# A change to a kernel

A Trainium2 kernel in Tile. Each change is traced through the code before it is run; then its result is given, and at the end why.

## The inputs

From the reference program:

~~~python
D_MODEL = 1024
BATCH = 1
SEQ = 2048
DEPTH = 1
HEAD_DIM = 64
RWKV_HEADS = 8
RWKV_WIDTH = RWKV_HEADS * HEAD_DIM
DECAY_LORA = 32
AAA_LORA = 32
ATTN_HEADS = 8
ATTN_WIDTH = ATTN_HEADS * HEAD_DIM
MIX_WIDTH = RWKV_WIDTH + ATTN_WIDTH
Q_RANK = 256
KV_RANK = 128
IDX_HEADS = 4
IDX_DIM = 64
TOPK_MAX = 256
Q_BLOCK = 128
NORM_EPS = 1e-6
LN_EPS = 1e-5
GN_EPS = 64e-5
SHIFT_SIZES = [RWKV_WIDTH, RWKV_WIDTH, RWKV_WIDTH, DECAY_LORA, AAA_LORA]
SHIFT_COLS = sum(SHIFT_SIZES)
IN_SIZES = [SHIFT_COLS, RWKV_WIDTH, Q_RANK, KV_RANK, IDX_DIM, IDX_HEADS, ATTN_WIDTH]
IN_COLS = sum(IN_SIZES)
SHIFT_SPLITS = np.cumsum(SHIFT_SIZES)[:-1].tolist()
IN_SPLITS = np.cumsum(IN_SIZES)[:-1].tolist()
kernel_name = "hymba_rwkv7_dsa_hybrid"
_drawn_inputs = setup_inputs
def setup_inputs(seed: int = 0) -> dict:
    key = jax.random.key(seed)
    ks = jax.random.split(key, 24)
    L = DEPTH
    f32 = jnp.float32
    nrm = lambda k, shape, scale: scale * jax.random.normal(k, shape, f32)
    gain = lambda k, shape: 1.0 + 0.05 * jax.random.normal(k, shape, f32)
    hd = (L, RWKV_HEADS, HEAD_DIM)
    return {
        "x": nrm(ks[0], (BATCH, SEQ, D_MODEL), 1.0),
        "norm_g": gain(ks[1], (L, D_MODEL)),
        "w_in": nrm(ks[2], (L, D_MODEL, IN_COLS), D_MODEL ** -0.5),
        "mu_shift": jax.random.uniform(ks[3], (L, SHIFT_COLS), f32),
        "w0": jax.random.uniform(ks[4], (L, RWKV_WIDTH), f32, -2.0, 2.0),
        "w_up": nrm(ks[5], (L, DECAY_LORA, RWKV_WIDTH), 0.5 * DECAY_LORA ** -0.5),
        "a0": nrm(ks[6], (L, RWKV_WIDTH), 0.5),
        "a_up": nrm(ks[7], (L, AAA_LORA, RWKV_WIDTH), 0.5 * AAA_LORA ** -0.5),
        "k_k": 0.85 + 0.05 * jax.random.normal(ks[8], hd, f32),
        "k_a": gain(ks[9], hd),
        "r_k": nrm(ks[10], hd, 0.1),
        "gn_g": gain(ks[11], hd),
        "gn_b": nrm(ks[12], hd, 0.02),
        "q_norm_g": gain(ks[13], (L, Q_RANK)),
        "kv_norm_g": gain(ks[14], (L, KV_RANK)),
        "w_uq": nrm(ks[15], (L, Q_RANK, ATTN_WIDTH), Q_RANK ** -0.5),
        "w_uk": nrm(ks[16], (L, ATTN_HEADS, KV_RANK, HEAD_DIM), KV_RANK ** -0.5),
        "w_uv": nrm(ks[17], (L, ATTN_HEADS, KV_RANK, HEAD_DIM), KV_RANK ** -0.5),
        "w_qidx": nrm(ks[18], (L, Q_RANK, IDX_HEADS * IDX_DIM), Q_RANK ** -0.5),
        "kidx_g": gain(ks[19], (L, IDX_DIM)),
        "kidx_b": nrm(ks[20], (L, IDX_DIM), 0.02),
        "w_out": nrm(ks[21], (L, MIX_WIDTH, D_MODEL), MIX_WIDTH ** -0.5),
        "final_g": gain(ks[22], (D_MODEL,)),
    }
def setup_inputs(seed=0):
    import zlib
    import numpy as np
    out = dict(_drawn_inputs(seed))
    spreads = {}
    factors = {'k_k': 200.0,
     'gn_g': 9.408,
     'gn_b': 24.479,
     'q_norm_g': 6.994,
     'kv_norm_g': 8.0,
     'kidx_g': 7.665,
     'kidx_b': 8.0,
     'w_up': 2.828,
     'k_a': 2.845,
     'r_k': 2.78}
    for name, (base, spread) in spreads.items():
        noise = np.random.default_rng([zlib.crc32(name.encode()), seed]).standard_normal(out[name].shape)
        drawn = base * np.exp(spread * noise) if base else spread * noise
        out[name] = __import__('jax').numpy.asarray(drawn.astype(out[name].dtype))
    for name, factor in factors.items():
        out[name] = (out[name] * factor).astype(out[name].dtype)
    return out
~~~

## The kernel

This version passes the check below. Parts that the changes do not touch are left out, as marked.

~~~python
from contextlib import ExitStack, contextmanager
import concourse.bass as bass
import concourse.tile as tile
from concourse import mybir
from concourse._compat import with_exitstack
F32 = mybir.dt.float32
F32R = mybir.dt.float32r
BF16 = mybir.dt.bfloat16
I32 = mybir.dt.int32
U16 = mybir.dt.uint16
F16 = mybir.dt.float16
AF = mybir.ActivationFunctionType
OP = mybir.AluOpType
AX = mybir.AxisListType
PSUM = bass.MemoryType.PSUM
T = 2048
D = 1024
NB = 16
NG = 4
KD = 8
HD = 64
NP = 4
TOPK = 256.0
BIG = 2.0 ** 100
STEPS = 12
LOW = -3.0e38
DEC = 0.6065306597126334
C_R, C_K, C_V, C_WD, C_GR, C_QD, C_KV, C_KI, C_WI, C_GA = (
    0, 512, 1024, 1536, 1600, 2112, 2368, 2496, 2560, 2564)
@with_exitstack
def kernel_body(ctx: ExitStack, tc: tile.TileContext, x, norm_g, w_in, mu_shift, w0, w_up, a0, a_up,
# ... lines 32 to 34 left out
    V, S, G, PE = nc.vector, nc.scalar, nc.gpsimd, nc.tensor
    dma = nc.sync.dma_start
    uid = [0]
    def nm(s):
        uid[0] += 1
        return f"{s}_{uid[0]}"
    consts = ctx.enter_context(tc.tile_pool(name="consts", bufs=1))
    def const(shape, dt, name):
        return consts.tile(shape, dt, name=name, tag=name)
    def dram(shape, dt, name):
        return tc.dram_tile(shape, dt, name=name)
# ... lines 46 to 56 left out
    def on_act(b):
        return b % 2 == 0
    ident = const([128, 128], F32, "ident")
    V.memset(ident, 1.0)
    G.affine_select(ident, ident, pattern=[[1, 128]], base=0, channel_multiplier=-1,
                    compare_op=OP.is_equal, fill=0.0)
# ... lines 63 to 72 left out
    def colvec(ap, n, name):
        t = const([128, n], F32, name)
        dma(t, ap.rearrange("(n p) -> p n", p=128))
        return t
# ... lines 77 to 102 left out
    def rpow(out_ap, in_ap):
        G.tensor_tensor(out_ap, in_ap, mhalf[:in_ap.shape[0], :in_ap.shape[-1]], op=OP.pow)
    def f32(ap):
        return ap.bitcast(F32)
    @contextmanager
    def later():
        old = tc.cur_priority
        tc.cur_priority = old + 1000000
        yield
        tc.cur_priority = old
    def pools(stack, name, side):
        return (stack.enter_context(tc.tile_pool(name=name, bufs=1, side=side, reuse_waits="tile")),
                stack.enter_context(tc.tile_pool(name=name + "p", bufs=1, side=side, space=PSUM, reuse_waits="tile")))
# ... lines 116 to 133 left out
    with tc.tile_pool(name="pB", bufs=1) as pb, tc.tile_pool(name="pBp", bufs=1, space=PSUM) as pbp:
        any_bad = pb.tile([128, 1], F32, name="any_bad", tag="any_bad")
        V.tensor_reduce(any_bad, bad, axis=AX.X, op=OP.max)
        rows = pbp.tile([1, 1], F32, name="rows", tag="rows")
        PE.matmul(rows, any_bad, ones1, start=True, stop=True)
        flag = pb.tile([1, 1], I32, name="flag", tag="flag")
        V.tensor_scalar(flag, rows, 0.5, None, op0=OP.is_gt)
# ... lines 141 to 143 left out
    if dbg:
        for n in dbg:
            v = locals().get(n)
            for i, t in enumerate(v if isinstance(v, list) else [v]):
# ... lines 148 to 151 left out
                o = nc.dram_tensor(f"dbg_{n}_{i}", list(t.shape), t.dtype, kind="ExternalOutput").ap()
                dma(o, t)
class NS:
    def __init__(self, d):
        self.__dict__.update(d)
def picker(e, tls, KI, wi_a, wi_s, fast):
    tc, dma, V, S, G, PE, f32, nm = e.tc, e.dma, e.V, e.S, e.G, e.PE, e.f32, e.nm
# ... lines 159 to 170 left out
        G.affine_select(cmask, cmask, pattern=[[-1, 128]], base=0, channel_multiplier=1,
                        compare_op=OP.is_ge, fill=LOW)
# ... lines 173 to 178 left out
    def queries(j):
# ... lines 180 to 186 left out
        for hp in range(2):
            pq = e.pss.tile([128, 2, 256], F32, name=nm("lg"), tag="lg", bufs=2)
# ... lines 189 to 199 left out
    def scores(b, qh, ql):
# ... lines 201 to 203 left out
        for c0 in range(0, n, 512):
            w = min(512, n - c0)
            wp = max(w, 256)
            for h in range(4):
                lg = e.pss.tile([128, 512], F32, name=nm("lg"), tag="lg", bufs=2)
# ... lines 209 to 223 left out
    def setup_fast():
        for i in range(STEPS + 1):
            V.memset(halves[:, i:i + 1], 0.5 ** (i + 1))
        V.memset(powers[:, 0:1], -1.0)
        V.memset(powers[:, 1:3], -2.0 / 3.0)
        for i in range(8):
            V.memset(iota8[:, i:i + 1], i + 1.0)
    def quick(b, xs, on_act):
        n = (b + 1) * 128
        TE = G if on_act else V
# ... lines 234 to 238 left out
        def col(i, w=1):
            return st[:, i:i + w]
# ... lines 241 to 245 left out
        V.tensor_reduce(col(0), vm, axis=AX.X, op=OP.min)
        V.tensor_reduce(col(1), vm, axis=AX.X, op=OP.max)
# ... lines 248 to 257 left out
        G.tensor_scalar(col(4, 2), col(2, 2) if on_act else col(0, 2), col(9), None, op0=OP.mult)
        G.tensor_tensor(col(4, 2), col(4, 2), col(6, 2), op=OP.mult)
# ... lines 260 to 279 left out
        V.max(out=col(32, 8), in_=xm[:, :n])
        G.tensor_scalar(col(28), col(27), -1.0, TOPK, op0=OP.mult, op1=OP.add)
        G.tensor_scalar(col(29), col(28), 8.0, None, op0=OP.min)
        V.scalar_tensor_tensor(col(40, 8), iota8, col(29), col(32, 8), op0=OP.is_equal, op1=OP.mult)
        V.tensor_reduce(col(30), col(40, 8), axis=AX.X, op=OP.add)
        th = col(30)
        V.tensor_scalar(col(40, 8), col(32, 8), th, 0.0, op0=OP.is_gt, op1=OP.add, accum_out=col(31))
        G.tensor_tensor(col(48), col(28), col(31), op=OP.subtract)
        G.tensor_scalar(col(49), col(48), -BIG, None, op0=OP.mult)
        G.tensor_scalar(col(50), col(48), 0.5, None, op0=OP.is_lt)
# ... lines 290 to 296 left out
    def exact(b, xs, on_act):
# ... lines 298 to 311 left out
        def col(i):
            return st[:, i:i + 1]
# ... lines 314 to 330 left out
        def rejected(cnt0, thr, res):
            c = st[:, cnt0:cnt0 + 16]
            if on_act:
                V.tensor_scalar(c, c, float(n), 0.5, op0=OP.add, op1=OP.mult)
            V.scalar_tensor_tensor(c, c, thr, c, op0=OP.is_lt, op1=OP.mult)
            V.tensor_reduce(col(res), c, axis=AX.X, op=OP.max)
# ... lines 337 to 341 left out
        V.scalar_tensor_tensor(low[:, :n], top[:, :n], col(34), low[:, :n], op0=OP.is_equal, op1=OP.mult)
        search(low, 16, 33, col(38) if on_act else col(37), 35)
        rejected(16, col(37), 39)
        V.tensor_tensor(col(40), col(39), col(37), op=OP.subtract)
        V.tensor_scalar(col(41), col(40), BIG, None, op0=OP.mult)
        ti = tls([128, 2], U16, "ti", 3)
        V.tensor_copy(ti[:, 1:2], col(34))
# ... lines 349 to 354 left out
        V.memset(col(42), 0.0)
        for i, c0 in enumerate(range(0, n, 512)):
            w = min(512, n - c0)
            xc = xs[:, c0:c0 + w]
# ... lines 359 to 369 left out
    def choose(js):
        for j in js:
            qh, ql = queries(j)
            for b in (2 * j, 2 * j + 1):
                xs = scores(b, qh, ql)
                with e.later():
                    (quick if fast else exact)(b, xs, e.on_act(b))
                yield
    def setup():
        setup_s()
        if fast:
            setup_fast()
    return setup, choose
def again(env):
    e = NS(env)
    with ExitStack() as st:
        e.ps_, e.pss = e.pools(st, "pS", "left")
        def tls(shape, dt, tag, bufs=1):
            return e.ps_.tile(shape, dt, name=e.nm(tag), tag=tag, bufs=bufs)
        KI = tls([128, T], F32R, "KI")
        e.G.dma_start(KI, e.d_ki)
        wi = tls([128, 2, NB, 4], F32, "wi")
        e.dma(wi, e.d_wi)
        setup, choose = picker(e, tls, KI, wi[:, 0], wi[:, 1], False)
        setup()
        for _ in choose(range(7, 0, -1)):
            pass
    with ExitStack() as st:
        env["pa"], env["ps"] = e.pools(st, "pT", "left")
        phase_t(env)
    with ExitStack() as st:
        env["pa"], env["ps"] = e.pools(st, "pW", "right")
        phase_w(env)
def phase_as(env):
    e = NS(env)
    nc, tc, pa, ps, dma, V, S, G, PE, f32, rpow, nm = (
        e.nc, e.tc, e.pa, e.ps, e.dma, e.V, e.S, e.G, e.PE, e.f32, e.rpow, e.nm)
    ident = e.ident
    def tl(shape, dt, tag, bufs=1):
        return pa.tile(shape, dt, name=nm(tag), tag=tag, bufs=bufs)
    def pst(shape, tag, bufs=1):
        return ps.tile(shape, F32, name=nm(tag), tag=tag, bufs=bufs)
    def t2(dt=F32):
        return tl([128, 512], dt, "t2", 6)
    def tls(shape, dt, tag, bufs=1):
        return e.ps_.tile(shape, dt, name=nm(tag), tag=tag, bufs=bufs)
    gb = tl([128, D], F32, "gb")
    dma(gb, bass.AP(tensor=e.norm_g.tensor, offset=e.norm_g.offset, ap=[[0, 128], [1, D]]))
    KI = tls([128, T], F32R, "KI")
    wi = tls([128, 2, NB, 4], F32, "wi")
    wi_a, wi_s = wi[:, 0], wi[:, 1]
    setup_s, choose = picker(e, tls, KI, wi_a, wi_s, True)
    carry = tl([128, 13], F32, "carry")
    V.memset(carry, 0.0)
    w2s = tl([128, 2, 512], F32R, "w2s")
    def lora_weights():
        raw = tl([128, KD, 128], F32, "wraw", 1).rearrange("p a b -> p (a b)").rearrange("p (a b) -> p a b", a=2)
        V.memset(raw, 0.0)
        for s in (0, 64):
            dma(raw[s:s + 32, 0, :], e.w_up[0])
            dma(raw[s + 32:s + 64, 1, :], e.a_up[0])
        S.activation(w2s, raw, AF.Copy)
        V.tensor_tensor(w2s[64:128], raw[64:128], f32(w2s)[64:128], op=OP.subtract)
    def load_w(cols, pad=False):
        raw = tl([128, KD, 128], F32, "wraw", 1)
        src = e.w_in[0].rearrange("(k p) c -> p k c", p=128)
        if pad:
            G.memset(raw, 0.0)
        for t0, s0, w in cols:
            dma(raw[:, :, t0:t0 + w], src[:, :, s0:s0 + w])
        wh = tl([128, KD, 128], F32R, "wh", 3)
        wl = tl([128, KD, 128], F32R, "wl", 3)
        S.activation(wh, raw, AF.Copy)
        V.tensor_tensor(wl, raw, f32(wh), op=OP.subtract)
        return wh, wl
    XH, XL = {}, {}
    def x_group(g):
# ... lines 447 to 449 left out
        for tb in range(4 * g, 4 * g + 4):
# ... lines 451 to 458 left out
            for hf in range(2):
                pt = pst([128, 4, 128], "tr", 2)
                for k in range(4):
                    kk = hf * 4 + k
                    PE.transpose(pt[:, k], xt[:, kk * 128:(kk + 1) * 128], ident)
                sl = (slice(None), slice(hf * 4, hf * 4 + 4), slice((tb % 4) * 128, (tb % 4) * 128 + 128))
                S.activation(xh[sl], pt, AF.Copy)
                V.tensor_tensor(xl[sl], pt, f32(xh)[sl], op=OP.subtract)
# ... lines 467 to 469 left out
    def x_again(g):
        XH[g] = tl([128, KD, 512], F32R, "xh", 2)
        XL[g] = tl([128, KD, 512], F32R, "xl", 2)
        G.dma_start(XH[g], e.d_x[g - 2][0])
        G.dma_start(XL[g], e.d_x[g - 2][1])
    def proj(w, g):
        wh, wl = w
        pm = pst([128, 512], "pm", 3)
        for k in range(KD):
            PE.matmul(pm, wh[:, k], XH[g][:, k], start=k == 0, stop=False)
            PE.matmul(pm, wh[:, k], XL[g][:, k], start=False, stop=False)
            PE.matmul(pm, wl[:, k], XH[g][:, k], start=False, stop=k == KD - 1)
        return pm
    def shift(pm, blk, mu, om):
        m1 = tl([128, 513], F32, "m1", 1)
        G.tensor_copy(m1[:, 0:1], carry[:, blk:blk + 1])
        S.activation(m1[:, 1:513], pm, AF.Copy, scale=mu)
        xs = t2()
        V.scalar_tensor_tensor(xs, pm, om, m1[:, 0:512], op0=OP.mult, op1=OP.add)
        G.tensor_copy(carry[:, blk:blk + 1], m1[:, 512:513])
        return xs
    def row_rsqrt(sqs, ncol, scale, eps, floor=None):
        sm = pst([128, 512], "sm", 1)
        rhs = e.ones1 if ncol == 1 else e.ones2
        for tb in range(4):
            for i, sq in enumerate(sqs):
                PE.matmul(sm[:, tb * ncol:(tb + 1) * ncol], sq[:, tb * 128:(tb + 1) * 128], rhs,
                          start=i == 0, stop=i == len(sqs) - 1)
        ss = tl([128, 16], F32, "ss", 2)
        n = 4 * ncol
        if floor is None:
            V.tensor_scalar(ss[:, :n], sm[:, :n], scale, eps, op0=OP.mult, op1=OP.add)
        else:
            V.tensor_scalar(ss[:, :n], sm[:, :n], floor, None, op0=OP.max)
        rs = tl([128, 16], F32, "rs", 2)
        rpow(rs[:, :n], ss[:, :n])
        return rs
    def row_spread(rs, ncol):
        pb = pst([128, 512], "tr", 2)
        w = 128 // ncol
        if ncol == 2:
            rx = t2()
            V.tensor_copy(rx.rearrange("p (a b) -> p a b", b=w), rs[:, :8, None].to_broadcast([128, 8, w]))
        for tb in range(4):
            src = rs[:, tb:tb + 1].to_broadcast([128, 128]) if ncol == 1 else rx[:, tb * 128:tb * 128 + 128]
            PE.transpose(pb[:, tb * 128:(tb + 1) * 128], src, ident)
        return pb
    def split_store(t, dst, sl):
        h = t2(F32R)
        l = t2(F32R)
        S.activation(h, t, AF.Copy)
        V.tensor_tensor(l, t, f32(h), op=OP.subtract)
        dma(dst[0][sl], f32(h))
        dma(dst[1][sl], f32(l))
    def index_proj(g, ws):
        t = t2()
        S.activation(t[0:68], proj(ws[0], g)[0:68], AF.Copy)
        qr, sqs = [], []
        for j in range(2):
            pm = proj(ws[1 + j], g)
            qr.append(t2())
            S.activation(qr[j], pm, AF.Copy)
        return t, qr
    def index_group(g, t, qr):
        sqs = []
        for j in range(2):
            sqs.append(t2())
            S.activation(sqs[j], qr[j], AF.Square)
        rsq = row_rsqrt(sqs, 1, 1.0 / 256, 1e-6)
# ... lines 539 to 548 left out
        ve = tl([128, 4], F32, "bve", 2)
        V.tensor_scalar(ve, mv[:, :, 1], 1e-5, None, op0=OP.add)
        rpow(rs, ve)
        for k in range(4):
            V.tensor_scalar(kn[:, k], pt[:, k][:, None, :].to_broadcast([128, 2, 64]),
                            mv[:, k, 0:1], rs[:, k:k + 1], op0=OP.subtract, op1=OP.mult)
        pk = pst([128, 512], "tr", 2)
# ... lines 556 to 558 left out
        V.tensor_scalar(kf, pk, e.kig, e.kib, op0=OP.mult, op1=OP.add)
# ... lines 560 to 563 left out
        for k in range(4):
            PE.transpose(pt[:, k], t[64:68, k * 128:(k + 1) * 128], ident[64:68, 64:68])
        S.activation(wi_a[:, 4 * g:4 * g + 4], pt, AF.Abs, scale=0.5)
        S.activation(wi_s[:, 4 * g:4 * g + 4], pt, AF.Sign)
        pb = row_spread(rsq, 1)
        for j in range(2):
            V.scalar_tensor_tensor(qr[j], qr[j], e.qgc[:, j:j + 1], pb, op0=OP.mult, op1=OP.mult)
            split_store(qr[j], e.d_cq, (slice(None), j, slice(g * 512, g * 512 + 512)))
    def lora(pm, g):
        xs = shift(pm, 12, e.mu_w, e.om_w)
# ... lines 574 to 578 left out
        V.tensor_tensor(wl, xs, f32(wh), op=OP.subtract)
        def part(p, which, bias, dst):
            def finish():
                pl = pst([128, 512], "tr", 2)
                sl = slice(p * 128, p * 128 + 128)
                PE.matmul(pl, w2s[:, which, sl], wh, start=True, stop=False)
                PE.matmul(pl, w2s[:, which, sl], wl, start=False, stop=True)
                at = t2()
                S.activation(at, pl, AF.Sigmoid, bias=bias[:, p:p + 1])
                dma(dst[p][:, g * 512:g * 512 + 512], at)
            return finish
        return [part(p, *x) for p in range(NP) for x in ((1, e.a0c, e.d_a), (0, e.w0c, e.d_sw))]
    def latent(pm, g):
        t = t2()
# ... lines 593 to 596 left out
        def finish():
            pb = row_spread(rs, 1)
            V.scalar_tensor_tensor(t, t, e.kvgc, pb, op0=OP.mult, op1=OP.mult)
            split_store(t, e.d_ckT, (slice(None), slice(g * 512, g * 512 + 512)))
            pt = pst([128, 4, 128], "tr", 2)
            for k in range(4):
# ... lines 603 to 611 left out
    def keys(p):
        def job(pm, g):
# ... lines 614 to 616 left out
            sq = t2()
            S.activation(sq, ks, AF.Square, scale=e.kkc[:, p:p + 1])
            rs = row_rsqrt([sq], 2, None, None, floor=1e-24)
            def finish():
                pb = row_spread(rs, 2)
                kk = t2()
                V.scalar_tensor_tensor(kk, ks, e.kkc[:, p:p + 1], pb, op0=OP.mult, op1=OP.mult)
                dma(e.d_kk[p][:, gsl], kk)
            return finish
        return job
    def shifted(p, blk, dst):
        def job(pm, g):
            xs = shift(pm, blk + p, e.mu_r[:, blk + p:blk + p + 1], e.om_r[:, blk + p:blk + p + 1])
            dma(dst[p][:, g * 512:g * 512 + 512], xs)
        return job
    def gate(p, dst):
        def job(pm, g):
            sg = t2()
            S.activation(sg, pm, AF.Silu)
            dma(dst[p][:, g * 512:g * 512 + 512], sg)
        return job
    jobs = dict(kv=([(0, C_KV, 128)], latent), lora=([(0, C_WD, 64), (64, C_WD, 64)], lora))
    for p in range(NP):
        c = p * 128
        jobs.update({f"r{p}": ([(0, C_R + c, 128)], shifted(p, 0, e.d_r)), f"gr{p}": ([(0, C_GR + c, 128)], gate(p, e.d_gr)),
                     f"k{p}": ([(0, C_K + c, 128)], keys(p)), f"v{p}": ([(0, C_V + c, 128)], shifted(p, 8, e.d_v)),
                     f"ga{p}": ([(0, C_GA + c, 128)], gate(p, e.d_ga))})
    def visit(gs, rounds, nxt=()):
        late = []
        for i, names in enumerate(rounds):
            some = [(load_w(jobs[n][0]), jobs[n][1]) for n in names.split()]
            for gi, g in enumerate(gs):
                for w, job in some:
                    pm = proj(w, g)
# ... lines 651 to 654 left out
                    if f:
                        late += f if isinstance(f, list) else [f]
                if i == len(rounds) - 1:
                    while late:
                        late.pop(0)()
                    if nxt:
                        x_again(nxt[gi])
            yield
    def index_weights():
        ws = [load_w([(0, C_KI, 64), (64, C_WI, 4)], pad=True)]
        if not hasattr(e, "kig"):
            e.__dict__.update(e.vectors())
            env.update(e.__dict__)
        return ws + [load_w([(0, C_QD + j * 128, 128)]) for j in range(2)]
    def mix(*gens):
        while next(gens[0], gens) is not gens:
            for x in gens[1:]:
                next(x, None)
    order = (2, 3, 0, 1)
    x_group(2)
    ws = index_weights()
    for i, g in enumerate(order):
        t, qr = index_proj(g, ws)
        if i < 3:
            x_group(order[i + 1])
        index_group(g, t, qr)
    lora_weights()
    dma(e.d_ki, f32(KI))
    dma(e.d_wi, wi)
    setup_s()
    shares = choose(range(7, 0, -1))
    for _ in range(2):
        next(shares)
    mix(visit((0, 1), ["r0 gr0 k0", "lora v0 ga0", "kv r1", "gr1 k1", "v1 ga1", "r2 gr2", "k2 v2", "ga2 r3", "gr3 k3",
                       "v3 ga3"], (2, 3)), shares)
    mix(visit((2, 3), ["r0 gr0 k0", "lora v0 ga0", "kv r1", "gr1 k1", "v1 ga1", "r2 gr2", "k2 v2", "ga2 r3", "gr3 k3",
                       "v3 ga3"]), shares)
    for _ in shares:
        pass
def phase_r(env):
    e = NS(env)
    nc, tc, pa, ps, dma, V, S, G, PE, f32, rpow, nm, ident = (
        e.nc, e.tc, e.pr, e.psr, e.dma, e.V, e.S, e.G, e.PE, e.f32, e.rpow, e.nm, e.ident)
    C = 64
    NC = 4
    W = 2 * C
    NU = 2 * NC
    HALF = (slice(0, 64), slice(64, 128))
    def tl(shape, dt, tag, bufs=1):
        return pa.tile(shape, dt, name=nm(tag), tag=tag, bufs=bufs)
    def pst(shape, tag, bufs=1):
        return ps.tile(shape, F32, name=nm(tag), tag=tag, bufs=bufs)
    restart = tl([128, NC, C], F32, "restart")
    V.memset(restart, 1.0)
    V.memset(restart[:, :, 0:1], 0.0)
    mask = tl([128, 2, 2, C], F32, "mask")
    V.memset(mask, 1.0)
    for i in range(2):
        V.memset(mask[HALF[i], i, 0], -1.0)
        for hs in HALF:
            for m, op in ((0, OP.is_gt), (1, OP.is_ge)):
                G.affine_select(mask[hs, i, m], mask[hs, i, m], pattern=[[1, C]], base=0, channel_multiplier=-1,
                                compare_op=op, fill=0.0)
    hsum = tl([128, 2, 64], F32, "hsum")
    V.memset(hsum, 0.0)
    for h in range(2):
        V.memset(hsum[HALF[h], h], 1.0)
    SB = {}
    step = [0] * NP
    for p in range(NP):
        for i in range(2):
            SB[p, i] = tl([128, 2, 64], F32, f"S{p}{i}")
            G.memset(SB[p, i], 0.0)
    fl = lambda t: t.rearrange("p a b -> p (a b)")
    def prep(tq, i):
        sl = slice(tq * W, tq * W + W)
        u = NS(dict(ps=(i, 2 + i), sl=sl, i=i))
        ld = tl([128, 5, NC, C], F32, "ld", 2)
        u.vt = tl([128, 2, C + W], F32, "vt", 2)
        for g, p in enumerate(u.ps):
            dma(ld[:, :, 2 * g:2 * g + 2].rearrange("p i a b -> p i (a b)"), e.d_rw[p][:, :, sl])
            if tq:
                dma(u.vt[:, g], e.d_v[p][:, tq * W - C:tq * W + W])
            else:
                dma(u.vt[:, g, C:], e.d_v[p][:, sl])
        if not tq:
            G.memset(u.vt[:, :, 0:C], 0.0)
        sw, kk, a, r, k = (ld[:, n] for n in range(5))
        u.r = r
        half = [slice(2 * g, 2 * g + 2) for g in range(2)]
        L = tl([128, NC, C], F32, "L")
        V.tensor_tensor_scan(fl(L), fl(restart), fl(sw), 0.0, OP.mult, OP.add)
        eL = tl([128, NC, C + 1], F32, "eL")
        G.memset(eL[:, :, 0:1], 1.0)
        S.activation(eL[:, :, 1:], L, AF.Exp, scale=-DEC)
        S.activation(L, L, AF.Exp, scale=DEC)
        u.eC = tl([128, NC], F32, "eC", 4)
        G.tensor_copy(u.eC, eL[:, :, C])
        u.X = tl([128, NC, 2, C], F32, "X", 4)
        u.BK = tl([128, NC, 2, C], F32, "BK", 2)
        bp, kp = u.BK[:, :, i], u.BK[:, :, 1 - i]
        G.tensor_tensor(bp, kk, a, op=OP.mult)
        for p, hf in zip(u.ps, half):
            V.tensor_scalar(a[:, hf], a[:, hf], e.kac[:, p:p + 1], e.oka[:, p:p + 1], op0=OP.mult, op1=OP.add)
        V.tensor_tensor(k, k, a, op=OP.mult)
        V.tensor_tensor(kp, k, L, op=OP.mult)
        G.tensor_tensor(bp, bp, L, op=OP.mult)
        V.tensor_tensor(u.X[:, :, 0], kk, eL[:, :, 0:C], op=OP.mult)
        V.tensor_tensor(u.X[:, :, 1], r, eL[:, :, 1:], op=OP.mult)
        u.E = tl([128, 2, NC, 2 * C], F32, "E", 4)
        mk = mask[:, i].rearrange("p a b -> p (a b)")[:, None, :].to_broadcast([128, NC, 2 * C])
        for h in range(2):
            pe = pst([128, NC, 2 * C], "rp", 1)
            for c in range(NC):
                PE.matmul(pe[:, c], u.BK[HALF[h], c].rearrange("p a b -> p (a b)"),
                          u.X[HALF[h], c].rearrange("p a b -> p (a b)"), start=True, stop=True)
            V.tensor_tensor(u.E[:, h], pe, mk, op=OP.mult)
        for p, hf in zip(u.ps, half):
            V.scalar_tensor_tensor(r[:, hf], r[:, hf], e.rkc[:, p:p + 1], k[:, hf], op0=OP.mult, op1=OP.mult)
        return u
    def prep2(u):
        pb = pst([128, 2, W], "rp", 1)
        PE.matmul(fl(pb), fl(hsum), fl(u.r), start=True, stop=True)
        u.bv = tl([128, 2, W], F32, "bv", 4)
        V.tensor_tensor(u.bv, pb, u.vt[:, :, C:], op=OP.mult)
        u.BT = tl([128, NC, 128], F32, "BT", 4)
        u.SV = tl([128, NC, 128], F32, "SV", 4)
        G.memset(u.SV[HALF[u.i]], 0.0)
        pt = pst([128, NC, 128], "rp", 1)
        for c in range(NC):
            PE.transpose(pt[:, c], u.BK[:, c].rearrange("p a b -> p (a b)"), ident)
        S.activation(u.BT, pt, AF.Copy)
        pt = pst([128, NC, 128], "rp", 1)
        for c in range(NC):
            g, o = divmod(c, 2)
            if u.i:
                PE.transpose(pt[0:64, c], u.vt[:, g, (o + 1) * C:(o + 2) * C], ident)
            else:
                PE.transpose(pt[:, c], u.vt[:, g, o * C:o * C + 128], ident)
        hs = HALF[1 - u.i]
        S.activation(u.SV[hs], pt[hs], AF.Copy)
    def inverse(us):
        du = e.dram([2, 2, NU, 32, 32], F32, nm("du"))
        dx = e.dram([2, 2, NU, 32, 32], F32, nm("dx"))
        A = tl([128, 32, 32], F32, "A")
        for i, u in enumerate(us):
            for k in range(2):
                ps_ = slice(64 * i + k * 32, 64 * i + k * 32 + 32)
                dma(du[k, i].rearrange("u s t -> s u t"),
                    u.E[ps_, :, :, k * 32:k * 32 + 32].rearrange("s h c t -> s (h c) t"))
        for j in range(4):
            dma(A[32 * j:32 * j + 32], du.rearrange("k i u s t -> (k i u) s t"))
        Xr = tl([128, 8, 32], F32, "Xr")
        G.memset(Xr, 0.0)
        for j in range(4):
            G.memset(Xr.rearrange("p i t -> p (i t)")[32 * j:32 * j + 32, j:256:36], 1.0)
        tmp = tl([128, 8, 32], F32, "Xtmp")
        for s in range(31):
            m, w = s // 4 + 1, 31 - s
            G.tensor_tensor(tmp[:, :m, :w], Xr[:, :m, s:s + 1].to_broadcast([128, m, w]),
                            A[:, s:s + 1, s + 1:].to_broadcast([128, m, w]), op=OP.mult)
            G.tensor_tensor(Xr[:, :m, s + 1:], Xr[:, :m, s + 1:], tmp[:, :m, :w], op=OP.add)
        dv = dx.rearrange("k i u (r j) t -> j (k i u) r t", j=4)
        for j in range(4):
            dma(dv[j], Xr[32 * j:32 * j + 32])
        TT = tl([128, NU, 64], F32, "TT", 2)
        for i in range(2):
            G.memset(TT[64 * i + 32:64 * i + 64, :, 0:32], 0.0)
            for k in range(2):
                dma(TT[64 * i + 32 * k:64 * i + 32 * k + 32, :, k * 32:k * 32 + 32],
                    dx[k, i].rearrange("u s t -> s u t"))
        return TT
    def merge(us, TT):
        XT = tl([128, NU, 32], F32, "XT")
        pm = tl([128, NU, 32], F32, "pm")
        pp = pst([128, NU, 32], "ch0", 1)
        q = [slice(32 * n, 32 * n + 32) for n in range(4)]
        for i, u in enumerate(us):
            V.transpose(XT[q[2 * i]], TT[q[2 * i], :, 0:32])
            for v in range(NU):
                PE.matmul(pp[q[2 * i + 1], v], u.E[q[2 * i], v // NC, v % NC, 32:64], XT[q[2 * i], v],
                          start=True, stop=True)
            S.activation(pm[q[2 * i + 1]], pp[q[2 * i + 1]], AF.Copy)
        pq = pst([128, NU, 32], "ch1", 1)
        for i, u in enumerate(us):
            for v in range(NU):
                PE.matmul(pq[q[2 * i], v], pm[q[2 * i + 1], v], TT[q[2 * i + 1], v, 32:64], start=True, stop=True)
            S.activation(TT[q[2 * i], :, 32:64], pq[q[2 * i]], AF.Copy)
    def chain(us, TT, y, g, o):
        c = 2 * g + o
        ch = f"ch{g}"
        S0, S1 = [], []
        for u in us:
            p = u.ps[g]
            S0.append(SB[p, step[p] % 2])
            step[p] += 1
            S1.append(SB[p, step[p] % 2])
        flat = lambda t: t.rearrange("p a b -> p (a b)")
        def read(plane, tag):
            pr = pst([128, 128], tag, 1)
            for i, u in enumerate(us):
                for h in range(2):
                    PE.matmul(pr[HALF[i], HALF[h]], u.E[:, h, c, plane * C:plane * C + C], u.SV[:, c, HALF[h]],
                              start=h == 0, stop=False, skip_group_check=True)
                PE.matmul(pr[HALF[i]], u.X[:, c, plane], flat(S0[i]), start=False, stop=True, skip_group_check=True)
            return pr
        R = tl([128, 128], F32, "R", 2)
        V.tensor_copy(R, read(0, ch))
        pz = pst([128, 128], ch, 1)
        SP = []
        for i, u in enumerate(us):
            SP.append(tl([128, 2, 64], F32, "SP", 4))
            S.activation(SP[i], S0[i], AF.Copy, scale=u.eC[:, c:c + 1])
            for h in range(2):
                PE.matmul(pz[HALF[i], HALF[h]], TT[HALF[i], h * NC + c], R[HALF[i], HALF[h]], start=True, stop=True)
            S.activation(u.SV[HALF[i], c], pz[HALF[i]], AF.Copy, scale=-1.0)
        pS = pst([128, 2, 64], ch, 1)
        for i, u in enumerate(us):
            for h in range(2):
                PE.matmul(pS[HALF[h], i], u.BT[:, c, HALF[h]], u.SV[:, c, HALF[h]], start=True, stop=True)
            for h in range(2):
                hs = HALF[h]
                V.scalar_tensor_tensor(S1[i][hs, h], pS[hs, i], u.eC[hs, c:c + 1], SP[i][hs, h],
                                       op0=OP.mult, op1=OP.add)
        S.activation(y[:, c], read(1, "py"), AF.Copy)
    def tail(us, y):
        yv = y.rearrange("t c (h i) -> t (c h) i", h=2)
        st = tl([128, 3, NU], F32, "gst", 2)
        V.tensor_reduce(st[:, 0], yv, axis=AX.X, op=OP.add)
        V.tensor_scalar(st[:, 0], st[:, 0], 1.0 / 64, None, op0=OP.mult)
        bc = lambda a: a[:, :, None].to_broadcast([128, NU, 64])
        V.tensor_tensor(yv, yv, bc(st[:, 0]), op=OP.subtract)
        sq = tl([128, NU, 64], F32, "ysq")
        S.activation(sq, yv, AF.Square)
        V.tensor_reduce(st[:, 1], sq, axis=AX.X, op=OP.add)
        V.tensor_scalar(st[:, 1], st[:, 1], 1.0 / 64, 64e-5, op0=OP.mult, op1=OP.add)
        rpow(st[:, 2], st[:, 1])
        V.tensor_tensor(yv, yv, bc(st[:, 2]), op=OP.mult)
        pt = pst([128, NC, 2, C], "py", 1)
        for c in range(NC):
            PE.transpose(pt[:, c].rearrange("p a b -> p (a b)"), y[:, c], ident)
        for i, u in enumerate(us):
            yo = tl([128, 2, W], F32, "yo", 1)
            gr = tl([128, 2, W], F32, "gr")
            for g, p in enumerate(u.ps):
                dma(gr[:, g], e.d_gr[p][:, u.sl])
                S.activation(yo[:, g].rearrange("p (a b) -> p a b", a=2), pt[:, 2 * g:2 * g + 2, i], AF.Identity,
                             scale=e.gng[:, p:p + 1], bias=e.gnb[:, p:p + 1])
            G.tensor_tensor(yo, yo, u.bv, op=OP.add)
            G.tensor_tensor(yo, yo, gr, op=OP.mult)
            for g, p in enumerate(u.ps):
                dma(e.d_y[p][:, u.sl], yo[:, g])
    def prepare(n):
        us = [prep(n, i) for i in range(2)]
        TT = inverse(us)
        for u in us:
            prep2(u)
        return us, TT
    N = T // W
    nxt = prepare(0)
    for n in range(N):
        us, TT = nxt
        merge(us, TT)
        if n + 1 < N:
            nxt = prepare(n + 1)
        y = tl([128, NC, 128], F32, "y", 2)
        for o in range(2):
            for g in range(2):
                chain(us, TT, y, g, o)
        with e.later():
            tail(us, y)
def phase_t(env):
    e = NS(env)
    nc, tc, pa, ps, dma, V, S, G, PE, f32, rpow, nm, ident = (
        e.nc, e.tc, e.pa, e.ps, e.dma, e.V, e.S, e.G, e.PE, e.f32, e.rpow, e.nm, e.ident)
    QB = 2
    W = QB * 128
    def tl(shape, dt, tag, bufs=1):
        return pa.tile(shape, dt, name=nm(tag), tag=tag, bufs=bufs)
    def pst(shape, tag, bufs=1):
        return ps.tile(shape, F32, name=nm(tag), tag=tag, bufs=bufs)
    ckT = [tl([128, T], F32R, f"ckT{i}") for i in range(2)]
    ck = [tl([128, NB, 128], F32R, f"ck{i}") for i in range(2)]
    for i in range(2):
        G.dma_start(ckT[i], e.d_ckT[i])
        G.dma_start(ck[i], e.d_ck[i])
    tr = lambda: tl([128, 512], F32, "sc", 10)
    wuk = tr().rearrange("p (h d) -> p h d", h=8)
    dma(wuk, e.w_uk[0].rearrange("h r d -> r h d"))
    wuq = [tr() for k in range(2)]
    for k in range(2):
        dma(wuq[k], e.w_uq[0, k * 128:k * 128 + 128, :])
    wuv = tr().rearrange("p (h d) -> p h d", h=8)
    dma(wuv, e.w_uv[0].rearrange("h r d -> r h d"))
    ukT = tr().rearrange("p (a b) -> p a b", a=NP)
    uqT = [tr().rearrange("p (a b) -> p a b", a=NP) for k in range(2)]
    pt = pst([128, 4, 128], "tr", 2)
    for p in range(NP):
        PE.transpose(pt[:, p], wuk[:, 2 * p:2 * p + 2].rearrange("p a b -> p (a b)"), ident)
    S.activation(ukT, pt, AF.Copy, scale=0.125)
    for k in range(2):
        pt = pst([128, 4, 128], "tr", 2)
        for p in range(NP):
            PE.transpose(pt[:, p], wuq[k][:, p * 128:p * 128 + 128], ident)
        S.activation(uqT[k], pt, AF.Copy)
    wch = tl([128, 2, 8, 128], F32R, "wch")
    wcl = tl([128, 2, 8, 128], F32R, "wcl")
    for k in range(2):
        for h in range(2):
            hs = slice(h * 64, h * 64 + 64)
            pt = pst([128, 4, 128], "tr", 2)
            for p in range(NP):
                PE.matmul(pt[:, p], uqT[k][hs, p], ukT[hs, p], start=True, stop=True)
            S.activation(wch[:, k, h::2], pt, AF.Copy)
            V.tensor_tensor(wcl[:, k, h::2], pt, f32(wch)[:, k, h::2], op=OP.subtract)
    uvh = tl([128, NP, 3, 64], F32R, "uvh")
    uvl = tl([128, NP, 3, 64], F32R, "uvl")
    for h in range(2):
        S.activation(uvh[:, :, 2 * h], wuv[:, h::2], AF.Copy)
# ... lines 974 to 978 left out
    G.affine_select(sel0, sel0, pattern=[[2, 2], [1, 2], [0, 64]], base=0, channel_multiplier=-1,
                    compare_op=OP.is_equal, fill=0.0)
# ... lines 981 to 983 left out
    def group(g):
        gsl = slice(g * W, g * W + W)
        cqs[g] = []
        for i in range(2):
            c = tl([128, 2, W], F32R, f"cq{i}", 1)
            G.dma_start(c, e.d_cq[i][:, :, gsl])
            cqs[g].append(c)
    def mask_in(g):
        for qb in range(QB * g, QB * g + QB):
            mks[qb] = tl([128, T], BF16, "mk", 3)
            dma(mks[qb][:, :(qb + 1) * 128], e.d_mask[qb])
    def onto(g, p):
# ... lines 996 to 999 left out
        ql = tl([128, 2, W], F32R, "ql", 2)
        pq = pst([128, 2, W], "om", 1)
        for h in range(2):
            for k in range(2):
                PE.matmul(pq[:, h], wch[:, k, 2 * p + h], cq[0][:, k], start=k == 0, stop=False)
                PE.matmul(pq[:, h], wch[:, k, 2 * p + h], cq[1][:, k], start=False, stop=False)
                PE.matmul(pq[:, h], wcl[:, k, 2 * p + h], cq[0][:, k], start=False, stop=k == 1)
        S.activation(qh, pq, AF.Copy)
        V.tensor_tensor(ql, pq, f32(qh), op=OP.subtract)
        return qh, ql
    def attend(g, p, qh, ql):
# ... lines 1011 to 1013 left out
        sums = tl([128, QB, 2], F32, "sums", 2)
        rs = tl([128, QB, 2, 2], F32R, "rs", 2)
        sums4 = tl([128, QB, 2, 4], F32, "sums4", 2)
        for q in range(QB):
# ... lines 1018 to 1020 left out
            PR = []
            for h in range(2):
                parts = []
                mx = tl([128, 8], F32, "mx", 4)
                for nt, c0 in enumerate(range(0, n, 512)):
                    w = min(512, n - c0)
                    wp = max(w, 256)
                    pS = pst([128, 512], "s", 1)
                    PE.matmul(pS[:, :wp], qh[:, h, qs], ckT[0][:, c0:c0 + wp], start=True, stop=False)
                    PE.matmul(pS[:, :wp], qh[:, h, qs], ckT[1][:, c0:c0 + wp], start=False, stop=False)
                    PE.matmul(pS[:, :wp], ql[:, h, qs], ckT[0][:, c0:c0 + wp], start=False, stop=True)
                    sc = tl([128, 512], F32, "sc", 10)
                    V.tensor_tensor_reduce(out=sc[:, :w], in0=pS[:, :w], in1=mks[qb][:, c0:c0 + w],
                                           scale=1.0, scalar=LOW, op0=OP.add, op1=OP.max,
                                           accum_out=mx[:, nt:nt + 1])
                    parts.append((sc, w))
                nt = len(parts)
                V.tensor_reduce(mx[:, 4:5], mx[:, :nt], axis=AX.X, op=OP.max, negate=True)
                for i, (sc, w) in enumerate(parts):
                    S.activation(sc[:, :w], sc[:, :w], AF.Exp, bias=mx[:, 4:5], accum_out=sums4[:, q, h, i:i + 1])
                V.tensor_reduce(sums[:, q, h:h + 1], sums4[:, q, h, :nt], axis=AX.X, op=OP.add)
                PR.append(parts)
            po = pst([128, 2, 128], "om", 1)
            for kb in range(0, qb + 1, 2):
# ... lines 1045 to 1054 left out
                for i in range(m):
                    rh = th[:, i].rearrange("p a b -> p (a b)")
                    PE.matmul(pof, ck[0][:, kb + i], rh, start=kb + i == 0, stop=False)
                    PE.matmul(pof, ck[1][:, kb + i], rh, start=False, stop=False)
                for i in range(m):
                    rl = tw[:, i].rearrange("p a b -> p (a b)")
                    PE.matmul(pof, ck[0][:, kb + i], rl, start=False, stop=kb + i == qb)
            S.activation(oh[:, :, qs], po, AF.Copy)
            V.tensor_tensor(ol[:, :, qs], po, f32(oh)[:, :, qs], op=OP.subtract)
# ... lines 1064 to 1071 left out
        S.activation(rh, rsT, AF.Copy)
        PE.matmul(pb, sel, rh, start=True, stop=True)
        ga = tl([128, W], F32, "ga", 1)
        dma(ga, e.d_ga[p][:, gsl])
        V.tensor_tensor(ga, ga, pb, op=OP.mult)
        for h in range(2):
            uh = uvh[:, p, h:h + 2].rearrange("p a b -> p (a b)")
            ul = uvl[:, p, h:h + 2].rearrange("p a b -> p (a b)")
            PE.matmul(pv, uh, oh[:, h], start=h == 0, stop=False)
            PE.matmul(pv, uh, ol[:, h], start=False, stop=False)
            PE.matmul(pv, ul, oh[:, h], start=False, stop=h == 1)
        V.tensor_tensor(ga, ga, pv, op=OP.mult)
        dma(e.d_y[4 + p][:, gsl], ga)
    items = [(g, p) for g in range(T // W) for p in range(NP)]
    nxt = onto(*items[0])
    for i, (g, p) in enumerate(items):
        if p == 0:
            mask_in(g)
        cur = nxt
        if i + 1 < len(items):
            nxt = onto(*items[i + 1])
        attend(g, p, *cur)
def phase_w(env):
    e = NS(env)
    nc, tc, pa, ps, dma, V, S, G, PE, f32, rpow, nm, ident = (
        e.nc, e.tc, e.pa, e.ps, e.dma, e.V, e.S, e.G, e.PE, e.f32, e.rpow, e.nm, e.ident)
    def tl(shape, dt, tag, bufs=1):
        return pa.tile(shape, dt, name=nm(tag), tag=tag, bufs=bufs)
    def pst(shape, tag, bufs=1):
        return ps.tile(shape, F32, name=nm(tag), tag=tag, bufs=bufs)
# ... lines 1102 to 1111 left out
    for tb in range(NB):
# ... lines 1113 to 1119 left out
        V.tensor_tensor(yl, yr, f32(yh), op=OP.subtract)
        xr = tl([128, D], F32, "xr", 1)
        dma(xr, e.x[0, ts, :])
        for hf in range(2):
            ds = slice(hf * 512, hf * 512 + 512)
            po = pst([128, 512], "po", 3)
            for m in range(8):
                PE.matmul(po, yh[:, m], wh[:, m, ds], start=m == 0, stop=False)
                PE.matmul(po, yh[:, m], wl[:, m, ds], start=False, stop=False)
            for m in range(8):
                PE.matmul(po, yl[:, m], wh[:, m, ds], start=False, stop=m == 7)
            V.tensor_tensor(xr[:, ds], po, xr[:, ds], op=OP.add)
        st = tl([128, 4], F32, "st", 3)
# ... lines 1133 to 1137 left out
_INS = ['x', 'norm_g', 'w_in', 'mu_shift', 'w0', 'w_up', 'a0', 'a_up', 'k_k', 'k_a', 'r_k', 'gn_g', 'gn_b',
        'q_norm_g', 'kv_norm_g', 'w_uq', 'w_uk', 'w_uv', 'w_qidx', 'kidx_g', 'kidx_b', 'w_out', 'final_g']
_OUTS = [((1, 2048, 1024), 'float32')]
def kernel(**inputs):
    import numpy as _np
    import concourse.bacc as _bacc
    import concourse.tile as _tile
    from concourse import mybir as _mybir
    from concourse.bass_utils import run_bass_kernel_spmd as _run
    nc = _bacc.Bacc("TRN2", target_bir_lowering=False, num_devices=1)
    arrays, args = {}, []
    for name in _INS:
        a = _np.ascontiguousarray(inputs[name])
        arrays[f"in_{name}_dram"] = a
        args.append(nc.dram_tensor(f"in_{name}_dram", a.shape, _mybir.dt.from_np(a.dtype), kind="ExternalInput").ap())
    for i, (shape, dtype) in enumerate(_OUTS):
        dt = _mybir.dt.from_np(_np.dtype(dtype))
        args.append(nc.dram_tensor(f"out_{i}_dram", shape, dt, kind="ExternalOutput").ap())
    with _tile.TileContext(nc, schedule_with_timeline_sim=True) as tc:
        kernel_body(tc, *args)
    r = _run(nc, [arrays], core_ids=[0])
    return r.results[0]["out_0_dram"]
~~~

## The check

Each version is built for the chip and then run in the instruction-level simulator with its race detector on. The run must end, and the outputs must be finite and agree with the reference within bounds. A version can fail by a data race, a semaphore race, a deadlock, NaN or inf, wrong values, a read of memory that it has not written, or a refusal by the build. The simulator fills memory that was never written with NaN and refuses most reads of bytes that still belong to an earlier tile. Tile gives a tile its slot at its first write; tiles of one tag take their slots in the order in which the code first writes them, while other ready work may be reordered; a deadlock over slots is found when the kernel is built.

## Change 1, to the kernel above

~~~diff
--- before.py
+++ after.py
@@ -700,6 +700,7 @@
     W = 2 * C
     NU = 2 * NC
     HALF = (slice(0, 64), slice(64, 128))
+    ORDER = mybir.DependencyInfo(mybir.DependencyClass.NoSync, mybir.DependencyReason.DATA)
     def tl(shape, dt, tag, bufs=1):
         return pa.tile(shape, dt, name=nm(tag), tag=tag, bufs=bufs)
     def pst(shape, tag, bufs=1):
@@ -719,14 +720,12 @@
     V.memset(hsum, 0.0)
     for h in range(2):
         V.memset(hsum[HALF[h], h], 1.0)
-    SB = {}
-    step = [0] * NP
-    for p in range(NP):
-        for i in range(2):
-            SB[p, i] = tl([128, 2, 64], F32, f"S{p}{i}")
-            G.memset(SB[p, i], 0.0)
+    SB = []
+    for j in range(2):
+        SB.append(tl([128, 2, 2, 2, 64], F32, f"S{j}"))
+        G.memset(SB[j], 0.0)
     fl = lambda t: t.rearrange("p a b -> p (a b)")
-    def prep(tq, i):
+    def prep(tq, i, eC):
         sl = slice(tq * W, tq * W + W)
         u = NS(dict(ps=(i, 2 + i), sl=sl, i=i))
         ld = tl([128, 5, NC, C], F32, "ld", 2)
@@ -748,7 +747,7 @@
         G.memset(eL[:, :, 0:1], 1.0)
         S.activation(eL[:, :, 1:], L, AF.Exp, scale=-DEC)
         S.activation(L, L, AF.Exp, scale=DEC)
-        u.eC = tl([128, NC], F32, "eC", 4)
+        u.eC = eC[:, i]
         G.tensor_copy(u.eC, eL[:, :, C])
         u.X = tl([128, NC, 2, C], F32, "X", 4)
         u.BK = tl([128, NC, 2, C], F32, "BK", 2)
@@ -780,6 +779,8 @@
         u.BT = tl([128, NC, 128], F32, "BT", 4)
         u.SV = tl([128, NC, 128], F32, "SV", 4)
         G.memset(u.SV[HALF[u.i]], 0.0)
+        bk = u.BK.rearrange("p c a b -> p c (a b)")
+        G.tensor_tensor(bk, bk, u.eC[:, :, None].to_broadcast([128, NC, 2 * C]), op=OP.mult)
         pt = pst([128, NC, 128], "rp", 1)
         for c in range(NC):
             PE.transpose(pt[:, c], u.BK[:, c].rearrange("p a b -> p (a b)"), ident)
@@ -827,7 +828,7 @@
     def merge(us, TT):
         XT = tl([128, NU, 32], F32, "XT")
         pm = tl([128, NU, 32], F32, "pm")
-        pp = pst([128, NU, 32], "ch0", 1)
+        pp = pst([128, NU, 32], "ch", 1)
         q = [slice(32 * n, 32 * n + 32) for n in range(4)]
         for i, u in enumerate(us):
             V.transpose(XT[q[2 * i]], TT[q[2 * i], :, 0:32])
@@ -835,48 +836,50 @@
                 PE.matmul(pp[q[2 * i + 1], v], u.E[q[2 * i], v // NC, v % NC, 32:64], XT[q[2 * i], v],
                           start=True, stop=True)
             S.activation(pm[q[2 * i + 1]], pp[q[2 * i + 1]], AF.Copy)
-        pq = pst([128, NU, 32], "ch1", 1)
+        pq = pst([128, NU, 32], "ch", 1)
         for i, u in enumerate(us):
             for v in range(NU):
                 PE.matmul(pq[q[2 * i], v], pm[q[2 * i + 1], v], TT[q[2 * i + 1], v, 32:64], start=True, stop=True)
             S.activation(TT[q[2 * i], :, 32:64], pq[q[2 * i]], AF.Copy)
-    def chain(us, TT, y, g, o):
-        c = 2 * g + o
-        ch = f"ch{g}"
-        S0, S1 = [], []
-        for u in us:
-            p = u.ps[g]
-            S0.append(SB[p, step[p] % 2])
-            step[p] += 1
-            S1.append(SB[p, step[p] % 2])
-        flat = lambda t: t.rearrange("p a b -> p (a b)")
+    def chain(us, TT, eC, y, n, o):
+        j = (2 * n + o) % 2
+        S0, S1 = SB[j], SB[1 - j]
+        slots = [(i, g, h) for g in range(2) for h in range(2) for i in range(2)]
         def read(plane, tag):
-            pr = pst([128, 128], tag, 1)
-            for i, u in enumerate(us):
-                for h in range(2):
-                    PE.matmul(pr[HALF[i], HALF[h]], u.E[:, h, c, plane * C:plane * C + C], u.SV[:, c, HALF[h]],
-                              start=h == 0, stop=False, skip_group_check=True)
-                PE.matmul(pr[HALF[i]], u.X[:, c, plane], flat(S0[i]), start=False, stop=True, skip_group_check=True)
+            pr = pst([128, 2, 128], tag, 1)
+            first = {}
+            for g, i in ((0, 0), (0, 1), (1, 0), (1, 1)):
+                m = PE.matmul(pr[HALF[i], g], us[i].X[:, 2 * g + o, plane], fl(S0[:, i, g]),
+                              start=i not in first, stop=False, skip_group_check=True)
+                if i in first:
+                    tc.add_manual_dep(m.ins, first[i].ins.name, ORDER, reason="first of its half")
+                else:
+                    first[i] = m
+            for i, g, h in slots:
+                m = PE.matmul(pr[HALF[i], g, HALF[h]], us[i].E[:, h, 2 * g + o, plane * C:plane * C + C],
+                              us[i].SV[:, 2 * g + o, HALF[h]], start=False, stop=True, skip_group_check=True)
+                tc.add_manual_dep(m.ins, first[i].ins.name, ORDER, reason="first of its half")
             return pr
-        R = tl([128, 128], F32, "R", 2)
-        V.tensor_copy(R, read(0, ch))
-        pz = pst([128, 128], ch, 1)
-        SP = []
+        R = tl([128, 2, 128], F32, "R")
+        V.tensor_copy(R, read(0, "ch"))
+        SP = tl([128, 2, 2, 64], F32, "SP")
+        for h in range(2):
+            V.tensor_tensor(SP[HALF[h]], S0[HALF[h], :, :, h],
+                            eC[HALF[h]].rearrange("p i (g o) -> p i g o", o=2)[:, :, :, o:o + 1].to_broadcast([64, 2, 2, 64]),
+                            op=OP.mult)
+        pz = pst([128, 2, 128], "ch", 1)
+        for i, g, h in slots:
+            PE.matmul(pz[HALF[i], g, HALF[h]], TT[HALF[i], h * NC + 2 * g + o], R[HALF[i], g, HALF[h]],
+                      start=True, stop=True)
         for i, u in enumerate(us):
-            SP.append(tl([128, 2, 64], F32, "SP", 4))
-            S.activation(SP[i], S0[i], AF.Copy, scale=u.eC[:, c:c + 1])
-            for h in range(2):
-                PE.matmul(pz[HALF[i], HALF[h]], TT[HALF[i], h * NC + c], R[HALF[i], HALF[h]], start=True, stop=True)
-            S.activation(u.SV[HALF[i], c], pz[HALF[i]], AF.Copy, scale=-1.0)
-        pS = pst([128, 2, 64], ch, 1)
-        for i, u in enumerate(us):
-            for h in range(2):
-                PE.matmul(pS[HALF[h], i], u.BT[:, c, HALF[h]], u.SV[:, c, HALF[h]], start=True, stop=True)
-            for h in range(2):
-                hs = HALF[h]
-                V.scalar_tensor_tensor(S1[i][hs, h], pS[hs, i], u.eC[hs, c:c + 1], SP[i][hs, h],
-                                       op0=OP.mult, op1=OP.add)
-        S.activation(y[:, c], read(1, "py"), AF.Copy)
+            S.activation(u.SV[HALF[i], o::2], pz[HALF[i]], AF.Copy, scale=-1.0)
+        pS = pst([128, 2, 2, 64], "ch", 1)
+        for i, g, h in slots:
+            PE.matmul(pS[HALF[h], i, g], us[i].BT[:, 2 * g + o, HALF[h]], us[i].SV[:, 2 * g + o, HALF[h]],
+                      start=True, stop=True)
+        for h in range(2):
+            V.tensor_tensor(S1[HALF[h], :, :, h], pS[HALF[h]], SP[HALF[h]], op=OP.add)
+        S.activation(y[:, o::2], read(1, "py"), AF.Copy)
     def tail(us, y):
         yv = y.rearrange("t c (h i) -> t (c h) i", h=2)
         st = tl([128, 3, NU], F32, "gst", 2)
@@ -905,22 +908,22 @@
             for g, p in enumerate(u.ps):
                 dma(e.d_y[p][:, u.sl], yo[:, g])
     def prepare(n):
-        us = [prep(n, i) for i in range(2)]
+        eC = tl([128, 2, NC], F32, "eC", 2)
+        us = [prep(n, i, eC) for i in range(2)]
         TT = inverse(us)
         for u in us:
             prep2(u)
-        return us, TT
+        return us, TT, eC
     N = T // W
     nxt = prepare(0)
     for n in range(N):
-        us, TT = nxt
+        us, TT, eC = nxt
         merge(us, TT)
         if n + 1 < N:
             nxt = prepare(n + 1)
         y = tl([128, NC, 128], F32, "y", 2)
         for o in range(2):
-            for g in range(2):
-                chain(us, TT, y, g, o)
+            chain(us, TT, eC, y, n, o)
         with e.later():
             tail(us, y)
 def phase_t(env):
~~~

### Trace

1. The hunks, in order.
- `ORDER` is a NoSync/DATA dependency record.
- The states go from eight tiles `S{p}{i}` of [128,2,64] to two tiles `S0`, `S1` of [128,2,2,2,64] (axes i, g, h, value), cleared by `G.memset`.
- `prep` takes `eC`. `u.eC` becomes `eC[:, i]` of a [128,2,NC] tile, tag "eC", 2 slots instead of 4.
- `prep2` multiplies `u.BK` in place by `eC` on GpSimd before its transposes.
- `merge` puts `pp` and `pq` on the one PSUM tag "ch".
- `chain` handles both g at once. Its tags are "ch" (pr, pz, pS), "py", R (1 slot) and SP (1 slot), and `read` gets manual edges.
- `prepare` returns `eC`, and the loop calls `chain` once per o.

2. State indices. `j = (2 * n + o) % 2` equals o. Trip n=0, o=0 reads SB[0] and writes SB[1]; o=1 reads SB[1] and writes SB[0]. Trip n=1, o=0 reads SB[0], the last one written. The final trip, n=15, o=1, reads SB[1]. `S1[HALF[h], :, :, h]` writes only the diagonal blocks. The off-diagonal blocks, which `fl(S0[:, i, g])` also reads, come from the two memsets and are never rewritten, so no NaN enters there.

3. Is the memset of a five-axis tile legal? It has four free axes, 2,2,2,64, all contiguous at 512 fp32. The Trainium skill describes an operand as a start address plus step/count pairs in a 4-D layout, with the partition count apart, so four free pairs fit even unmerged. Space: 2 × 2048 = 4096 bytes, against 8 × 512 = 4096 before.

4. Algebra of `prep2`. Before, the update was S1 = pS·eC + S0·eC, with eC per output channel. `pS[HALF[h], i, g]` has its partitions from the columns of `BT[:, c, HALF[h]]`, which are the partitions of BK. Scaling BK row p, chunk c by eC[p, c] scales exactly output row p. The new sum `pS + SP` with SP = S0·eC gives the same value. The exponent is at most 64·0.6065 ≈ 38.8 in size, so eC is near 1e-17 at worst, far from underflow in fp32.

5. Does any reader need the unscaled BK after that multiply? Once it is built, the readers of `u.BK` are the `pe` matmuls in `prep`, traced earlier, and the transposes in `prep2`, traced later. `inverse` reads only `u.E`. The in-place write has a tracked WAR on the matmuls and a RAW to the transposes. `u.eC[:, :, None]` broadcast to [128,4,128] matches `bk`, and all operands are SBUF, as GpSimd needs. BK still has two slots for the two live units.

6. eC lifetime. `prepare(0)` takes slot 0 and `prepare(1)` slot 1, and chain(0) reads slot 0. `prepare(2)` is traced in iteration 1, after chain(0), so its first write waits for readers that are all ahead of it. Both halves are written by `G.tensor_copy(u.eC, eL[:, :, C])` with i=0 and i=1 before `SP` reads either. The rearranged `eC[HALF[h]]` is [64,2,2,2]; taking `o:o + 1` gives chunk 2g+o, as the matmuls use.

7. `read`, the accumulation bits. `pr` is [128,2,128] fp32, 1 KiB, inside one bank. For half i the matmul at g=0 has start=True and clears the whole bank over that half's two quadrants. The g=1 matmul has start=False, finds clear bits and overwrites. The other half's start clears different quadrants. The E matmuls then add into 64-column pieces, all already written by the X matmuls. Every (i,g,h) region receives exactly one X and one E contribution.

8. Could the scheduler put a start=False matmul before its half's start=True? The g=1 outputs are disjoint from the g=0 outputs. The line `tc.add_manual_dep(m.ins, first[i].ins.name, ORDER, ...)` supplies an edge between them. Direction: the documented `issue_after` adds an edge to `ins` from each later instruction, so "from" is the dependent; here that is `m`, the later one. Among the non-first matmuls any order is right, because whichever arrives first overwrites and the other adds. NoSync is enough: on TensorE, matmuls start and complete in program order per the Trainium skill.

9. Which row tiles share a bank × quadrant? X, E and pS matmuls contract over all 128 partitions. For `pz`, i=0 uses rows 0-63 into partitions 0-63 and i=1 uses rows 64-127 into 64-127, so no quadrant sees two row tiles. `pp` and `pq` now share a bank: `pq`'s first write must wait for both ScalarE copies that read `pp`, and those follow all its matmuls. Each `pz` matmul is a complete group, so later clears of the bits touch no open sum.

10. Tag "ch" with one slot. Sequence: pp, pq, pr, pz, pS, pr, pz, pS. pp→pq goes through the `pm` copies; pq→pr through the TT copies; pr→pz through `V.tensor_copy(R, ...)`; pz→pS through the SV copies; pS→next pr through the two S1 adds. Each release needs only work already traced, so no cycle forms.

11. Tag "py": chain(n) o=0, o=1, then the tail's `pt`, then chain(n+1). The tail has a late priority, but its operands do not depend on chain(n+1), so it can always run when that slot blocks. R(o=1) waits for the o=0 `pz` matmuls; SP(o=1) waits for the o=0 adds, which precede it on VectorE.

12. Cross-engine access in one bank: ScalarE reads `pz[HALF[i]]` after the matmuls, and VectorE alone reads `pr` on "ch" and `pS`. Tile serialises same-bank pairs of engines within a tensor.

13. Operand shapes. `SP[HALF[h]]`, `S0[HALF[h], :, :, h]` and the broadcast are each [64,2,2,64], three free axes, the count that the 3-D tensor_tensor layout holds. Both SBUF inputs start at partition 0 or both at 64, one quadrant. The S1 add has one PSUM input only. `u.SV[HALF[i], o::2]` and `y[:, o::2]` pick chunks o and o+2, matching g=0,1 of `pz` and `pr`.

14. WAR on state: the S1 write at o=1 targets SB[0], still read by the `read(1, "py")` of o=0 and by SP; tile tracking orders it after them. The current `read(1)` uses S0, untouched by this step, and the updated SV, as before.

15. Names: `step` and `flat` have no remaining user; `fl`, `tc` and `mybir` are in scope; `prepare` and its callers agree on three results. R shrinks to 1024 bytes from 2 × 512, and SP to 1024 from 4 × 512. Where pools `pr` and `psr` are opened is left out, but demand does not grow.

16. Weighing: no fault was found. The riskiest access is the start=False write of `pr[HALF[i], 1]`, closed by the manual edge to `first[i]`. Remaining doubt lies in the builder's acceptance of that call and of the many-axis operands. The forecast is a pass.

Verdict before the run: it passes the check (chance of passing: 87 in 100).

### Result

The version passed the check.

## Why change 1 passed

A near version failed with a data race:

~~~text
PsumBankConflict: PSUM bank conflict (core 0): PE WRITE(py_1318_7861) and the earlier PE WRITE(py_1318_7861) both use PSUM bank 7, partitions 64-95, and nothing orders them: the earlier instruction is PE instruction #3352 and engine PE is only synchronized with PE instructions through #3341. PSUM collision: two Tensor Engine matmuls from different row tiles (stationary operands at SBUF partitions 0 and 64, tiling mode 64x64) write the same PSUM bank quadrant (partitions 64-127 and 64-127) without ordering. The PE array runs different row tiles of one tiling mode concurrently; on trn2 this is NRT error 1004 (PSUM_COLLISION) at 4 or more fp32 columns per matmul and silently wrong sums at 1-2 c [cut]
~~~

From that version to this one:

~~~diff
--- before.py
+++ after.py
@@ -723,5 +723,5 @@
     SB = []
     for j in range(2):
-        SB.append(tl([128, 2, 2, 64], F32, f"S{j}"))
+        SB.append(tl([128, 2, 2, 2, 64], F32, f"S{j}"))
         G.memset(SB[j], 0.0)
     fl = lambda t: t.rearrange("p a b -> p (a b)")
@@ -849,6 +849,6 @@
             pr = pst([128, 2, 128], tag, 1)
             first = {}
-            for i, g, h in slots:
-                m = PE.matmul(pr[HALF[i], g, HALF[h]], us[i].X[HALF[h], 2 * g + o, plane], S0[HALF[h], i, g],
+            for g, i in ((0, 0), (0, 1), (1, 0), (1, 1)):
+                m = PE.matmul(pr[HALF[i], g], us[i].X[:, 2 * g + o, plane], fl(S0[:, i, g]),
                               start=i not in first, stop=False, skip_group_check=True)
                 if i in first:
@@ -861,9 +861,11 @@
                 tc.add_manual_dep(m.ins, first[i].ins.name, ORDER, reason="first of its half")
             return pr
-        R = tl([128, 2, 128], F32, "R", 2)
+        R = tl([128, 2, 128], F32, "R")
         V.tensor_copy(R, read(0, "ch"))
-        SP = tl([128, 2, 2, 64], F32, "SP", 2)
-        V.tensor_tensor(SP, S0, eC.rearrange("p i (g o) -> p i g o", o=2)[:, :, :, o:o + 1].to_broadcast([128, 2, 2, 64]),
-                        op=OP.mult)
+        SP = tl([128, 2, 2, 64], F32, "SP")
+        for h in range(2):
+            V.tensor_tensor(SP[HALF[h]], S0[HALF[h], :, :, h],
+                            eC[HALF[h]].rearrange("p i (g o) -> p i g o", o=2)[:, :, :, o:o + 1].to_broadcast([64, 2, 2, 64]),
+                            op=OP.mult)
         pz = pst([128, 2, 128], "ch", 1)
         for i, g, h in slots:
@@ -876,5 +878,6 @@
             PE.matmul(pS[HALF[h], i, g], us[i].BT[:, 2 * g + o, HALF[h]], us[i].SV[:, 2 * g + o, HALF[h]],
                       start=True, stop=True)
-        V.tensor_tensor(S1, pS, SP, op=OP.add)
+        for h in range(2):
+            V.tensor_tensor(S1[HALF[h], :, :, h], pS[HALF[h]], SP[HALF[h]], op=OP.add)
         S.activation(y[:, o::2], read(1, "py"), AF.Copy)
     def tail(us, y):
~~~

The easiest place to break is `read`, where several matmuls fill one `pr` bank. In the near version the state term used `us[i].X[HALF[h], 2 * g + o, plane]` with `S0[HALF[h], i, g]`. The stationary operand started at partition 0 or 64 by h, while both products went to `pr[HALF[i], ...]`. The message names these as two row tiles, "tiling mode 64x64", on partitions 64-127 of bank 7 in a `py` tile. The pair is likely two X matmuls of i=1 with different h. The `ORDER` edges are NoSync and point only to `first[i]`, so they give queue order and no wait.

The passing line takes `us[i].X[:, 2 * g + o, plane]` with `fl(S0[:, i, g])`. It contracts over all 128 partitions, so no second row tile exists. The E matmuls do the same, and `pz` keeps rows `HALF[i]` on outputs `HALF[i]`. The full contraction is right only because each state is block-diagonal. `G.memset(SB[j], 0.0)` zeroes the whole [128, 2, 2, 2, 64] tile, and `S1[HALF[h], :, :, h]` writes only the diagonal blocks.

The deciding rule is in the message and in the Trainium skill's PSUM page: different row tiles of one tiling mode may not write one bank × quadrant without ordering.

On a chip. No chip run of this version is shown, and a pass in the simulator leaves that open.

The trace in hindsight. The forecast was right. Step 9 decided it: "X, E and pS matmuls contract over all 128 partitions", and `pz` keeps one row tile per quadrant. Step 16 called the start=False write the riskiest access; the near run points to the row tiles instead.

Step 15 is false in "R shrinks to 1024 bytes from 2 × 512": 2 × 512 is 1024, so R is unchanged. Step 2 drew only the absence of NaN from the memsets; the off-diagonal zeros also keep the values right.

Step 8 inferred the edge direction from `issue_after`. The pass settles that the builder accepts the call and the many-axis operands. The pools opened in left-out lines, noted in step 15, did not stop the build.

To carry over. When matmuls that accumulate into one PSUM bank are regrouped, list each one's stationary start partition and row count against its output quadrants. If the contraction is widened to all partitions to keep one row tile, check that the extra blocks are zeroed and never rewritten.
